# A change to a kernel

A Trainium2 kernel in raw Bass. Each change is traced through the code before it is run; then its result is given, and at the end why.

## The inputs

From the reference program:

~~~python
D_MODEL = 1024
BATCH = 1
SEQ = 1024
DEPTH = 2
DEC_BATCH = 8
DEC_SEQ = 8
PAST_LEN = 256
PAGE_SIZE = 128
N_A = DEPTH // 2
N_B = DEPTH - N_A
RET_HEADS = 8
RET_DK = D_MODEL // RET_HEADS
RET_DV = 2 * RET_DK
RET_QK_W = RET_HEADS * RET_DK
RET_V_W = RET_HEADS * RET_DV
RET_IN_W = 2 * RET_QK_W + 2 * RET_V_W
RET_CHUNK = 128
ROPE_BASE = 10000.0
SB_HEADS = 16
SB_DH = D_MODEL // SB_HEADS
SB_W = SB_HEADS * SB_DH
SB_IN_W = 2 * SB_W
SB_QBLOCK = 128
SB_BIAS_INIT = -6.0
EPS = 1e-6
kernel_name = "yoco_retention_stickbreaking_step"
F32 = jnp.float32
_drawn_inputs = setup_inputs
def setup_inputs(seed: int = 0) -> dict:
    key = jax.random.key(seed)
    ks = jax.random.split(key, 24)
    n_pages = PAST_LEN // PAGE_SIZE
    n_used = DEC_BATCH * n_pages
    n_pool = n_used + max(n_used // 4, 1)
    nrm = jax.random.normal
    page_table = jax.random.permutation(ks[0], n_pool)[:n_used].reshape(DEC_BATCH, n_pages).astype(jnp.int32)
    return {
        "x_prompt": nrm(ks[1], (BATCH, SEQ, D_MODEL), F32),
        "x_sample": nrm(ks[2], (DEC_BATCH, DEC_SEQ, D_MODEL), F32),
        "state_ret": 0.1 * nrm(ks[3], (N_A, DEC_BATCH, RET_HEADS, RET_DK, RET_DV), F32),
        "cache_k": nrm(ks[4], (n_pool, PAGE_SIZE, SB_HEADS, SB_DH), F32),
        "cache_v": nrm(ks[5], (n_pool, PAGE_SIZE, SB_HEADS, SB_DH), F32),
        "page_table": page_table,
        "c_prompt": nrm(ks[6], (BATCH, D_MODEL), F32),
        "c_sample": nrm(ks[7], (DEC_BATCH, D_MODEL), F32),
        "ada_w": nrm(ks[8], (DEPTH, D_MODEL, 3 * D_MODEL), F32) * D_MODEL ** -0.5,
        "ada_b": 0.01 * nrm(ks[9], (DEPTH, 3 * D_MODEL), F32),
        "norm_g": 1.0 + 0.05 * nrm(ks[10], (DEPTH, D_MODEL), F32),
        "ret_w_in": nrm(ks[11], (N_A, D_MODEL, RET_IN_W), F32) * D_MODEL ** -0.5,
        "ret_norm_g": 1.0 + 0.05 * nrm(ks[12], (N_A, RET_V_W), F32),
        "ret_w_out": nrm(ks[13], (N_A, RET_V_W, D_MODEL), F32) * RET_V_W ** -0.5,
        "kv_norm_g": 1.0 + 0.05 * nrm(ks[14], (D_MODEL,), F32),
        "w_kv": nrm(ks[15], (D_MODEL, 2 * SB_W), F32) * D_MODEL ** -0.5,
        "sb_q_g": 1.0 + 0.05 * nrm(ks[16], (N_B, SB_DH), F32),
        "sb_k_g": 1.0 + 0.05 * nrm(ks[17], (SB_DH,), F32),
        "sb_w_in": nrm(ks[18], (N_B, D_MODEL, SB_IN_W), F32) * D_MODEL ** -0.5,
        "sb_w_out": nrm(ks[19], (N_B, SB_W, D_MODEL), F32) * SB_W ** -0.5,
        "sb_bias": SB_BIAS_INIT + 0.5 * nrm(ks[20], (N_B, SB_HEADS), F32),
    }
def setup_inputs(seed=0):
    import zlib
    import numpy as np
    out = dict(_drawn_inputs(seed))
    spreads = {}
    factors = {'ret_norm_g': 2.675, 'sb_q_g': 42.999, 'sb_bias': 5.026}
    for name, (base, spread) in spreads.items():
        noise = np.random.default_rng([zlib.crc32(name.encode()), seed]).standard_normal(out[name].shape)
        drawn = base * np.exp(spread * noise) if base else spread * noise
        out[name] = __import__('jax').numpy.asarray(drawn.astype(out[name].dtype))
    for name, factor in factors.items():
        out[name] = (out[name] * factor).astype(out[name].dtype)
    return out
~~~

## The kernel

This version passes the check below. Parts that the changes do not touch are left out, as marked.

~~~python
import math
from contextlib import ExitStack
import concourse.bass as bass
from concourse import mybir
from concourse.alu_op_type import AluOpType as ALU
ACT = mybir.ActivationFunctionType
AX = mybir.AxisListType
F32 = mybir.dt.float32
F32R = mybir.dt.float32r
I32 = mybir.dt.int32
P = 128
D = 1024
KD = D // P
SEQ = 1024
NPT = SEQ // P
NT = NPT + 1
DB, DS = 8, 8
NS = DB * DS
# ... lines 19 to 22 left out
H = 8
DK, DV = 128, 256
AH = 16
# ... lines 26 to 31 left out
        def sem(name):
            made.append(nc.alloc_semaphore(f"{prefix}_{name}"))
            return made[-1]
# ... lines 35 to 62 left out
        at = nc.sbuf_base
# ... lines 64 to 84 left out
        first = FirstWeights(nc, "ao", t_in["sb_w_out"][0], KD)
# ... lines 86 to 89 left out
class Persistent:
    def __init__(self, nc, ctx, t_in):
        def sb(name, shape, dt=F32):
            return ctx.enter_context(nc.sbuf_tensor(name, shape, dt))
# ... lines 94 to 96 left out
        gate_at = nc.sbuf_base
        self.gate = sb("gate", [NC, 2, D])
        self.parts = nc.alloc_sbuf_tensor_at("kq_parts", [P, 2, NB // P, P], F32R, offset=gate_at)
        self.take = nc.alloc_sbuf_tensor_at("pa_take", [P, 4, NB], F32, offset=gate_at)
# ... lines 101 to 113 left out
        self.attended = nc.dram_tensor("attended", (D, NT * P), F32, kind="Internal").ap()
# ... lines 115 to 117 left out
        at = -(-nc.sbuf_base // 32) * 32
# ... lines 119 to 124 left out
    QKV = 2 * DK + DV
    def __init__(self, nc, loaded):
        QKV = self.QKV
        self.loaded = loaded
        self.at = at = at_top(nc, 2 * KD * (QKV + DV) * 4)
# ... lines 130 to 141 left out
def opening(nc, t_in, ps, h, head):
    ctx = ExitStack()
    with ctx:
        def sb(name, shape, dt=F32):
            return ctx.enter_context(nc.sbuf_tensor(f"op_{name}", shape, dt))
        sem = semaphores(nc, ctx, "op")
# ... lines 148 to 156 left out
        bias = sb("bias", [P, NB])
# ... lines 158 to 165 left out
        def bank(name, n=1):
            return ctx.enter_context(nc.psum_tensor(f"op_{name}", [P, n, NB], F32))
# ... lines 168 to 173 left out
        squared, rooted, inverted, scaled, turned, taken = (sem("squared"), sem("rooted"), sem("inverted"), sem("scaled"),
# ... lines 175 to 260 left out
        def _(dve):
# ... lines 262 to 277 left out
            def take(t):
                r = rows(t)
                dve.wait_ge(turned, t + 1)
                for n in range(2):
                    src = tr[:, 2 * (t % 2) + n, :].rearrange("p (k c) -> p k c", c=P)[:, :, 0:r]
                    dst = h.raw[:, 4 * n:4 * n + 4, t * P:t * P + r] if t < NPT else h.raw_s[:, 4 * n:4 * n + 4, :]
                    nc.vector.tensor_copy(dst, src).then_inc(taken, 1)
# ... lines 285 to 310 left out
def tile_preparation(nc, ps, sem, sets, x, xn, full, squares, small, tr, proj, xn_free, h_free):
# ... lines 312 to 321 left out
    def act_slot(act, n, s):
# ... lines 323 to 331 left out
        if n == 0 and s in unrated:
# ... lines 333 to 337 left out
            nc.scalar.activation(root[0:r, s:s + 1], ss[0:r, s:s + 1], ACT.Sqrt, scale=1.0 / D,
                                 bias=ps.eps[0:r]).then_inc(rooted, 1)
# ... lines 340 to 386 left out
def product(nc, dst, h_hi, h_lo, w_hi, w_lo, t, before=None):
# ... lines 388 to 423 left out
def retention_heads(nc, t_in, t_out, ps, h_in, w_of, first, ahead, block, sem):
    ctx = ExitStack()
    with ctx:
        def sb(name, shape, dt=F32):
            return ctx.enter_context(nc.sbuf_tensor(f"rt_{name}", shape, dt))
        h_hi, h_lo, h_raw, h_raw_s = h_in.hi, h_in.lo, h_in.raw, h_in.raw_s
        R = 2
        CR = 10
        QKV = 2 * DK + DV
# ... lines 433 to 436 left out
        state = sb("state", [P, DV])
# ... lines 438 to 450 left out
        rot = sb("rot", [P, R, 2, DK])
        k_hi = sb("k_hi", [P, R, DK], F32R)
        k_lo = sb("k_lo", [P, R, DK], F32R)
# ... lines 454 to 456 left out
        v_hi = sb("v_hi", [P, R, DV], F32R)
        v_lo, v = overlaid(nc, ctx, "rt_v_lo", "rt_v", [P, R, DV])
        q_hi = sb("q_hi", [P, R, P], F32R)
        q_lo = sb("q_lo", [P, R, P], F32R)
        qk_t = sb("qk_t", [P, R, 2, P])
        q_diag = sb("q_diag", [P, DB, NS])
        assert nc.sbuf_base >= ahead.gates_at, (nc.sbuf_base, ahead.gates_at)
        probs_hi = sb("probs_hi", [P, P], F32R)
        probs_lo, probs = overlaid(nc, ctx, "rt_probs_lo", "rt_probs", [P, P])
        state_hi = sb("state_hi", [P, DV], F32R)
        state_lo = sb("state_lo", [P, DV], F32R)
# ... lines 468 to 478 left out
        def bank(name, n=1):
            return ctx.enter_context(nc.psum_tensor(f"rt_{name}", [P, n, NB], F32))
        acc, acc_g = ahead.acc, bank("acc_g", 2)
        tr, sc, out, st = bank("tr"), bank("sc"), bank("out"), bank("st")
        consts = sem("consts")
# ... lines 484 to 486 left out
        taken, taken_g, rotated, turned = sem("taken"), sem("taken_g"), sem("rotated"), sem("turned")
        turned_out, scored, masked, attended = sem("turned_out"), sem("scored"), sem("masked"), sem("attended")
# ... lines 489 to 496 stand in the diff
        first_made, first_hi, first_lo = sem("first_made"), sem("first_hi"), sem("first_lo")
# ... lines 498 to 505 left out
        PARTS = NPT // 2
# ... lines 507 to 512 stand in the diff
        TURN_ORDER = [0, 1, NPT // 2, 2, 3]
# ... lines 514 to 582 left out
        def _(pool):
# ... lines 584 to 613 stand in the diff
        def _(pe):
            pe.sem_inc(projected, CR)
            pe.sem_inc(projected_g, 1)
            pe.sem_inc(attended, CR)
            pe.sem_inc(gate_made, 1)
            def turn(h, t):
                pe.wait_ge(rotated, after(h, t))
# ... lines 621 to 626 left out
            def score(h, t):
                r = rows(t)
                pe.wait_ge(turned_out, after(h, t))
                pe.wait_ge(masked, freed(h, t, 1))
                if t == 0:
# ... lines 632 to 642 stand in the diff
                        for c in range(4):
                            b, tokens = 4 * (c % 2) + 2 * (c // 2) + i, slice(32 * (c % 2), 32 * (c % 2) + 32)
# ... lines 645 to 669 stand in the diff
                        for g in range(4):
                            dst = (acc[:, 0], st[:, 0], acc[:, 1], tr[:, 0])[g]
                            part = slice(32 * g, 32 * (g + 1))
                            last = nc.tensor.matmul(dst[:, i * DV:(i + 1) * DV], k_own[part, i, :], v[part, t % R, :],
                                                    start=i == 0, stop=True, skip_group_check=True, tile_position=(32 * g, 0))
                last.then_inc(attended, 1)
# ... lines 676 to 697 left out
            def gate_part(h):
                pe.wait_ge(ada_loaded, (h + 1) * 16)
                pe.wait_ge(cond_s, h + 1)
                pe.wait_ge(masked, after(h, NPT))
                for c in range(4):
# ... lines 703 to 711 stand in the diff
                m = TURN_ORDER[n]
                if n == 0:
                    pe.wait_ge(new_ready, h + (CR + 1))
                else:
                    pe.wait_ge(o_out, h * TURNS + (n + 1))
                for t in range(2 * m, min(2 * m + 2, NT)):
                    pe.wait_ge(rated, after(h, t))
# ... lines 719 to 721 left out
                last.then_inc(o_turned, 1)
# ... lines 723 to 729 stand in the diff
                    def before(k, t=t):
# ... lines 731 to 738 left out
                    else:
                        product(nc, acc[:, t % 2, 0:QKV], h_hi, h_lo, w_hi, w_lo, t, before).then_inc(projected, 1)
                    if t:
                        turn(h, t - 1)
                    elif not first:
# ... lines 744 to 750 stand in the diff
                    else:
# ... lines 752 to 769 left out
            for k in range(first.KT):
                if k == 3:
                    turn_o(H - 1, TURNS - 1)
                a = ahead.a_raw[:, 0, k, :] if k < ahead.own else o_t[:, k - ahead.own, 0:P]
                nc.tensor.matmul(acc[:, 0, :], a, first.raw[:, k, :], start=k == 0, stop=k == first.KT - 1).then_inc(first_made, 1)
# ... lines 775 to 785 stand in the diff
                    src = acc[:, t % 2, :]
                else:
                    act.wait_ge(merged, h + 1)
                    src = qkv_s
# ... lines 790 to 805 stand in the diff
                if t == NPT:
# ... lines 807 to 813 stand in the diff
                r, src = rows(t), out[0:rows(t), 0, 0:DV]
                if t < NPT:
                    act.wait_ge(attended, after(h, t))
# ... lines 817 to 827 left out
            def split_g(h, q):
                act.wait_ge(g_loaded, (h + 1) * 16)
                nc.scalar.copy(g_hi[:, 4 * q:4 * q + 4, :], g_raw[:, 4 * q:4 * q + 4, :]).then_inc(g_hi_s, 1)
            def head(h, last, opens=False):
                for t in range(NT):
                    if t >= 3:
                        take_o(h, t - 3)
# ... lines 835 to 842 stand in the diff
                        split_samples()
                for t in range(NT):
                    if t < 3:
                        take_o(h, NT + t - 3)
                    if t == 3:
                        act.wait_ge(inverted, h + 1)
                        act.wait_ge(o_taken, after(h, NPT))
                        nc.scalar.activation(root[:], ss[:], ACT.Sqrt, scale=1.0 / DV, bias=ps.eps[:]).then_inc(rooted, 1)
# ... lines 851 to 857 stand in the diff
# ... lines 858 to 876 left out
            def fill_x(part, k):
                cols = slice(part * 2 * P, (part + 1) * 2 * P)
                nc.scalar.activation(h_raw[:, k, cols], h_raw[:, k, cols], ACT.Identity, scale=ps.gain[:, 0, k, 0:1],
                                     bias=ps.shift[:, 0, k, 0:1]).then_inc(h_full, 1)
# ... lines 881 to 900 left out
        def _(dve):
# ... lines 902 to 930 left out
            dve.sem_inc(own, own_n.up())
# ... lines 932 to 934 left out
            def gate_part(h):
                dve.wait_ge(gate_made, h + 2)
                for c in range(4):
# ... lines 938 to 946 stand in the diff
                halves = raw[0:r, t % R].rearrange("p n (a c) -> p n a c", a=2)
                table = sin[0:r, t].rearrange("p (a c) -> p a c", a=2)
                nc.vector.tensor_tensor(by_cos[0:r], raw[0:r, t % R], cos[0:r, t].unsqueeze(1).to_broadcast([r, 2, DK]), ALU.mult)
                for a in range(2):
                    last = nc.vector.tensor_tensor(by_sin[0:r, :, a * 64:(a + 1) * 64], halves[:, :, 1 - a, :],
                                                   table[:, a, :].unsqueeze(1).to_broadcast([r, 2, 64]), ALU.mult)
# ... lines 953 to 968 stand in the diff
                dve.wait_ge(rotated, after(h, NPT))
                for g in range(4):
                    part, b = slice(32 * (g % 2), 32 * (g % 2) + 32), 4 * (g % 2) + 2 * (g // 2)
                    last = nc.vector.tensor_tensor(k_own[32 * g:32 * (g + 1)], rot[part, NPT % R, 1, :].unsqueeze(1).to_broadcast([32, 2, DK]),
                                                   own_rows[part, b:b + 2].unsqueeze(2).to_broadcast([32, 2, DK]), ALU.mult)
                last.then_inc(k_own_s, 1)
            def join(h):
                dve.wait_ge(attended, after(h, NPT))
# ... lines 977 to 979 left out
            def update(h, t, opens):
                decay = tables[:, 0 if t < NPT else 1, 2, bass.ds(h, 1)]
                dve.wait_ge(attended, after(h, t))
# ... lines 983 to 995 stand in the diff
                    join(h)
                    for n, src in enumerate((acc[:, 0], acc[:, 1], st[:, 0], tr[:, 0])):
# ... lines 998 to 1002 left out
                    nc.vector.tensor_scalar(old[:], old[:], decay, None, ALU.mult).then_inc(new_ready, 1)
                    dve.sem_inc(state_ready, 1)
            def steps(h, s, opens):
# ... lines 1006 to 1012 stand in the diff
                nc.vector.tensor_tensor(w_lo[:, part, :], w_raw[:, part, :], w_hi[:, part, :].bitcast(F32),
                                        ALU.subtract).then_inc(w_lo_s, 1)
            def split_g(h, q):
                dve.wait_ge(g_hi_s, h * 2 + (q + 1))
                part = slice(4 * q, 4 * q + 4)
                nc.vector.tensor_tensor(g_lo[:, part, :], g_raw[:, part, :], g_hi[:, part, :].bitcast(F32),
                                        ALU.subtract).then_inc(g_lo_s, 1)
# ... lines 1020 to 1053 left out
            def head(h, last, opens=False):
                for t in range(NT):
# ... lines 1056 to 1058 left out
                    if t == NPT:
                        dve.wait_ge(projected, after(h, t))
                        dve.wait_ge(taken, h * NT + CR)
                        nc.vector.tensor_copy(qkv_s[:], acc[0:NS, t % 2, :]).then_inc(own, own_n.up())
                        dve.wait_ge(own, own_n.now())
                        nc.vector.tensor_tensor(qkv_s[:], qkv_s[:], acc[NS:P, t % 2, :], ALU.add).then_inc(merged, 1)
# ... lines 1065 to 1071 stand in the diff
                        split_samples()
                for t in range(NT):
                    if t:
                        steps(h, NT + t, opens)
# ... lines 1076 to 1119 left out
    def __init__(self, u, heads, c0, n, first, last, b=None):
        self.u, self.heads, self.c0, self.n, self.first, self.last, self.b = u, heads, c0, n, first, last, b
        self.scans = max(1, len(heads))
        self.wide = n * self.scans
        self.closes = heads[-1:] != (0,)
# ... lines 1125 to 1132 left out
        def sb(name, shape, dt=F32):
            nonlocal at
            made = nc.alloc_sbuf_tensor_at(f"sa_{name}", shape, dt, offset=at)
            at += -(-4 * math.prod(shape[1:]) // 32) * 32
            return made
# ... lines 1138 to 1144 left out
        self.bias = sb("bias", [P, 2])
# ... lines 1146 to 1161 left out
class PairBuffers:
    def __init__(self, nc):
        self.at = at = -(-nc.sbuf_base // 32) * 32
        def sb(name, shape, dt=F32):
            nonlocal at
            made = nc.alloc_sbuf_tensor_at(f"pa_{name}", shape, dt, offset=at)
            at += -(-4 * math.prod(shape[1:]) // 32) * 32
            return made
        self.parts = nc.alloc_sbuf_tensor_at("kq_parts_q", [P, 2, 2, NB // P, P], F32R, offset=at)
        self.k_t = sb("k_t0", [P, 2, SEQ], F32R)
        self.q_hi = sb("q_hi0", [P, 2, SEQ], F32R)
# ... lines 1173 to 1179 stand in the diff
        self.g_out = sb("g_out", [P, 2, NB])
        self.end = at
HEAD_LOADS = 12
def load_heads(sp, ps, pair, k_t, q_hi, q_lo, signal):
# ... lines 1184 to 1197 left out
        self.at = pairs.at
# ... lines 1199 to 1204 left out
        at = pairs.gates_at + SEQ * 4
# ... lines 1206 to 1208 left out
        at = pairs.queries_at + KD * SEQ * 4
# ... lines 1210 to 1216 left out
def attention(nc, t_in, t_out, ps, proj, first, sa, held, pairs, kq_stored, ctx, sem):
    with ctx:
        def sb(name, shape, dt=F32):
            return ctx.enter_context(nc.sbuf_tensor(f"pa_{name}", shape, dt))
        PAIRS = AH // 2
        UNITS = PAIRS * NPT
# ... lines 1223 to 1225 left out
        pieces = []
# ... lines 1227 to 1232 left out
        HALF = len(pieces) // 2
        at = HALF + 13 - 9
# ... lines 1235 to 1239 left out
        NPC = len(pieces)
# ... lines 1241 to 1243 left out
        ends = [max(p for p in range(NPC) if pieces[p].u == u) for u in range(UNITS)]
        def sums_done(p):
            return len([n for n in range(p + 1) if pieces[n].closes])
# ... lines 1247 to 1256 left out
        def keys_read(p):
            return [(in_small(p), hh, key_column(p) + 1, key_column(p) + pieces[p].n + 1) for hh in pieces[p].heads]
        def keys_written(p):
            return [(in_small(p), hh, key_column(p), key_column(p) + pieces[p].n) for hh in pieces[p].heads]
        def last_reader(p):
            if pieces[p].b is not None:
# ... lines 1263 to 1269 stand in the diff
        head_rows, bias = pairs.head_rows, pairs.bias
        w_t = sb("w_t", [P, WR, NB])
        v2 = sb("v2", [P, 2, NPT, 2 * DH])
        k_t = [pairs.k_t, sb("k_t1", [P, 2, SEQ], F32R)]
        q_hi = [pairs.q_hi, sb("q_hi1", [P, 2, SEQ], F32R)]
        q_lo = [pairs.q_lo, sb("q_lo1", [P, 2, SEQ], F32R)]
        take_after = sb("take", [P, TR - 4, NB])
# ... lines 1277 to 1280 left out
        def after(p):
            return after_small if in_small(p) else after_key
        def take(p):
            return ps.take[:, p % TR] if p % TR < 4 else take_after[:, p % TR - 4]
        def bank(name, n=1):
            return ctx.enter_context(nc.psum_tensor(f"pa_{name}", [P, n, NB], F32))
# ... lines 1287 to 1361 left out
        def wait_taken(engine, p):
            if on_vector(p):
# ... lines 1364 to 1369 stand in the diff
            for n, count in enumerate(KQ_STORES):
# ... lines 1371 to 1373 left out
        def _(sp):
# ... lines 1375 to 1408 left out
            def load_values(b):
                if b >= RING:
                    sp.wait_ge(attended, sums_done(sample_at[b - RING]))
# ... lines 1412 to 1415 left out
            load_g(0)
# ... lines 1417 to 1423 stand in the diff
                at = pieces[p]
# ... lines 1425 to 1497 left out
        def _(pe):
# ... lines 1499 to 1543 left out
            def turn_w(p):
                n = pieces[p].wide
                pe.wait_ge(weighed, p + 1)
                wait_turning(pe, "weights", p)
                dst = turning("weights", p)
                for b in range(n // P):
                    last = nc.tensor.transpose(dst[:, b * P:(b + 1) * P], take(p)[:, b * P:(b + 1) * P], ps.ident[:])
                if pieces[p].b is not None:
                    last = nc.tensor.transpose(dst[0:NS, NPG * P:(NPG + 1) * P], take(p)[:, PAST:NK], ps.ident[:])
                last.then_inc(w_turned, 1)
            def attend(p):
                at = pieces[p]
                wait_taken(pe, p)
# ... lines 1557 to 1564 stand in the diff
                if at.first and at.u % 4 == 0 and at.u >= NPT:
                    pe.wait_ge(out_taken, at.u // 4 - 1)
                if at.u % NPT == 0 and at.first:
                    pe.wait_ge(loaded["v"][pair % 2], 16 * (pair // 2 + 1))
                blocks = at.n // P
                for b in range(blocks):
                    for hh in range(2):
                        values = v2[:, pair % 2, at.c0 // P + b, hh * DH:(hh + 1) * DH]
                        if len(at.heads) == 2:
                            weights = w_t[:, p % WR, (hh * blocks + b) * P:(hh * blocks + b + 1) * P]
                        else:
                            weights = w_t[:, (p - 1 + hh) % WR, b * P:(b + 1) * P]
                        last = nc.tensor.matmul(out[hh * DH:(hh + 1) * DH, at.u // 4 % 2, t % 4 * P:(t % 4 + 1) * P], values,
                                                weights, start=at.first and b == 0, stop=at.last and b == blocks - 1,
                                                tile_position=(0, hh * DH))
                last.then_inc(attended, 1)
# ... lines 1581 to 1623 left out
            for p in range(NPC):
# ... lines 1625 to 1629 left out
                    turn_pages(*page_slots[p])
# ... lines 1631 to 1647 stand in the diff
            pe.wait_ge(sticks, NPC)
# ... lines 1649 to 1748 left out
        def _(dve):
# ... lines 1750 to 1819 left out
            def gate(u):
                pair, t = where(u)
                dve.wait_ge(attended, sums_done(ends[u]))
                if u % NPT < 4:
                    dve.wait_ge(loaded["g"][pair % 2], 16 * (pair // 2 + 1))
                own = g_t[:, pair % 2, t // 4 * NB:(t // 4 + 1) * NB]
                dst = held.own_raw[:, t // 4 * NB:(t // 4 + 1) * NB] if pair == PAIRS - 1 else own
                nc.vector.tensor_tensor(dst, out[:, u // 4 % 2, :], own, ALU.mult).then_inc(out_taken, 1)
# ... lines 1828 to 1836 stand in the diff
                    dve.wait_ge(g_stored[0], 16 * (NPT // 2))
# ... lines 1838 to 1841 left out
                    nc.vector.tensor_tensor(y, y, opened_s, ALU.mult).then_inc(s_opened, 1)
# ... lines 1843 to 1851 left out
            for p in range(NPC):
                if p:
# ... lines 1854 to 1861 stand in the diff
                    take_gates()
                if p - 1 in new_slots and new_slots[p - 1] == 2:
                    ready_samples()
                if sample_before(p, LAG + 2) is not None:
                    own_heads(sample_before(p, LAG + 2))
                if sample_before(p, LAG + 4) is not None:
                    gate_sample(sample_before(p, LAG + 4))
# ... lines 1869 to 1875 stand in the diff
                cols, hi = slice(t * P, (t + 1) * P), held.hi(t)
                nc.vector.tensor_tensor(held.lo[:, t - held.FIRST], held.raw[:, t - held.FIRST],
                                        hi[:, 0:held.LOADED].bitcast(F32), ALU.subtract)
                nc.vector.tensor_tensor(held.own_lo[:, cols], held.own_raw[:, cols],
                                        hi[:, held.LOADED].bitcast(F32), ALU.subtract).then_inc(a_lo_s, 1)
# ... lines 1881 to 1891 left out
def retained_out(nc, t_in, ps, first, x, rated, proj, ahead, kept, block, sem):
    ctx = ExitStack()
    with ctx:
        def sb(name, shape, dt=F32):
            return ctx.enter_context(nc.sbuf_tensor(f"ro_{name}", shape, dt))
# ... lines 1897 to 1932 left out
        def slot(n, k):
# ... lines 1934 to 2143 left out
def shared_kv_and_queries(nc, t_in, t_out, ps, x, rated, proj, pairs, kq_stored, handed, block, sem):
    ctx = ExitStack()
    with ctx:
        def sb(name, shape, dt=F32):
            return ctx.enter_context(nc.sbuf_tensor(f"kq_{name}", shape, dt))
# ... lines 2149 to 2166 left out
        tr = ctx.enter_context(nc.psum_tensor("kq_tr", [P, 4, NB], F32))
# ... lines 2168 to 2171 left out
        taken, squared, summed, rooted, normed, ready = (sem("taken"), sem("squared"), sem("summed"), sem("rooted"),
# ... lines 2173 to 2239 left out
        x_stored, gates_stored, consts = sem("x_stored"), sem("gates_stored"), sem("consts")
# ... lines 2241 to 2245 left out
        def _(sp):
# ... lines 2247 to 2252 left out
            for c, (w, n, _, _, _) in enumerate(chunks):
# ... lines 2254 to 2269 left out
                elif c == 3:
# ... lines 2271 to 2273 left out
                    sp.dma_start(full_flat[0:NC, 0:2 * D], t_in["ada_b"][1:2, 0:2 * D].to_broadcast([NC, 2 * D])).then_inc(bias_loaded, 16)
            sp.wait_ge(x_stored, 32)
            sp.wait_ge(gates_stored, 16)
# ... lines 2277 to 2283 stand in the diff
            sp.wait_ge(heads_loaded, 16 * HEAD_LOADS)
            sp.wait_ge(taken, len(steps))
# ... lines 2286 to 2349 left out
        def _(act):
# ... lines 2351 to 2356 left out
            for s, (c, t) in enumerate(steps):
# ... lines 2358 to 2363 left out
                if chunks[c][2] is not None:
# ... lines 2365 to 2376 left out
                    nc.scalar.activation(root[0:r, m % 2, :], ss[0:r, m % 2, :], ACT.Sqrt, scale=1.0 / DH,
                                         bias=ps.eps[0:r]).then_inc(rooted, 1)
# ... lines 2379 to 2395 left out
        def _(dve):
# ... lines 2397 to 2402 left out
            for s, (c, t) in enumerate(steps):
# ... lines 2404 to 2442 left out
                if s == ADA_ADD:
                    dve.wait_ge(ada_used, ADA_STEPS)
                    dve.wait_ge(bias_loaded, 16)
                    for n in range(2 * CG):
# ... lines 2447 to 2450 left out
                        if mid < c1:
                            gate = ps.gate[:, 1, mid - 2 * D:c1 - 2 * D]
                            last = nc.vector.tensor_tensor(gate, src[:, mid - c0:CW], gate, ALU.add)
                    last.then_inc(mod_added, 1)
                if s == ADA_ADD + 2:
# ... lines 2456 to 2458 left out
                    nc.vector.scalar_tensor_tensor(ps.gain[:, 2, :, :], m[:, 1], 1.0, ps.norm_g[:].unsqueeze(2).to_broadcast([P, KD, NC]),
                                                   ALU.add, ALU.mult).then_inc(mod_ready, 1)
                    dve.wait_ge(mod_ready, 1)
                if 3 <= t < 3 + SPLITS and c + 1 < len(chunks):
# ... lines 2463 to 2470 stand in the diff
                pool.wait_ge(parts_lo, m + 1)
# ... lines 2472 to 2513 left out
        at = at_top(nc, KT * NB * 4)
# ... lines 2515 to 2520 left out
    at = nc.sbuf_base
# ... lines 2522 to 2529 left out
        at = at_top(nc, 2 * NS * KD * 4 + 2 * SEQ * KD * 4 + 4 * KD * NB * 4)
        self.at = at
# ... lines 2532 to 2574 left out
        last = nc.tensor.matmul(dst, hi, w_lo, start=False, stop=t == NPT and k == KD - 1)
# ... lines 2576 to 2581 left out
def output(nc, t_in, t_out, ps, first, sa, held):
    ctx = ExitStack()
    with ctx:
        def sb(name, shape, dt=F32):
            return ctx.enter_context(nc.sbuf_tensor(f"ao_{name}", shape, dt))
        sem = semaphores(nc, ctx, "ao")
# ... lines 2588 to 2797 left out
    t_in = {name: nc.dram_tensor("in_" + name, a.shape, mybir.dt.from_np(a.dtype), kind="ExternalInput").ap()
            for name, a in arrays.items()}
# ... lines 2800 to 2803 left out
~~~

## The check

Each version is built for the chip and then run in the instruction-level simulator with its race detector on. The run must end, and the outputs must be finite and agree with the reference within bounds. A version can fail by a data race, a semaphore race, a deadlock, NaN or inf, wrong values, a read of memory that it has not written, or a refusal by the build. The simulator fills memory that was never written with NaN and refuses most reads of bytes that still belong to an earlier tile. The race detector takes semaphore waits and drains, with what follows from them, as order. Queue order serves between TensorE's matmuls and transposes, except in the row-tile case below; on another engine it does not order a compute instruction's write after an earlier compute instruction's read, whatever the distance. It also counts as data races, when nothing orders them, two engines on one PSUM bank and 32-partition quadrant, reads included; two matmuls from different row tiles of one tiling mode into one bank and quadrant; and two Pool instructions in which different Q7 cores both read or both write the same 16 partitions, the cores being counted from each operand's start partition. A wait on an engine's compute instruction covers its earlier compute instructions. Most reads of SBUF or PSUM bytes last written under another tensor's name are refused, padding included.

## Change 1, to the kernel above

~~~diff
--- before.py
+++ after.py
@@ -489,8 +489,7 @@
         o_taken, state_ready, new_ready = sem("o_taken"), sem("state_ready"), sem("new_ready")
         rooted, inverted, rated, cleared = sem("rooted"), sem("inverted"), sem("rated"), sem("cleared")
         state_stored, old_stored, o_stored = sem("state_stored"), sem("old_stored"), sem("o_stored")
-        raw_taken, v_lo_s, k_lo_s = sem("raw_taken"), sem("v_lo"), sem("k_lo")
-        q_lo_s, probs_lo_s, state_lo_s = sem("q_lo"), sem("probs_lo"), sem("state_lo")
+        raw_taken, rests = sem("raw_taken"), sem("rests")
         o_turned, o_out, last_stored = sem("o_turned"), sem("o_out"), sem("last_stored")
         own = sem("own")
         ahead_loaded, ahead_hi = sem("ahead_loaded"), sem("ahead_hi")
@@ -507,6 +506,12 @@
         H_READY = PARTS * KD + 1
         def after(h, t):
             return h * NT + (CR + t + 1)
+        PARTED = NPT - 1
+        def parted(opens, t):
+            return not opens and t < PARTED
+        PER_HEAD = 5 * PARTED - 2
+        def rests_by(h, t):
+            return (h - 1) * PER_HEAD + (5 * t + 3 if t else 3)
         GATES = 5
         G_PARTS = [(0, 0), (0, 1), (1, 0), None, (1, 1), (2, 0), (2, 1), (3, 0), (3, 1)]
         G_ENDS = {1: 0, 4: 1, 6: 2, 8: 3}
@@ -584,30 +589,30 @@
             nc.gpsimd.memset(q_diag[:], 0.0).then_inc(cleared, 1)
             def rest_of_state(h, t):
                 pool.wait_ge(state_ready, after(h, t))
-                nc.gpsimd.tensor_tensor(state_lo[:], state[:], state_hi[:].bitcast(F32), ALU.subtract).then_inc(state_lo_s, 1)
+                nc.gpsimd.tensor_tensor(state_lo[:], state[:], state_hi[:].bitcast(F32), ALU.subtract).then_inc(rests, 1)
             def rest_of_probs(h, t):
                 pool.wait_ge(masked, after(h, t))
-                nc.gpsimd.tensor_tensor(probs_lo[:], probs[:], probs_hi[:].bitcast(F32), ALU.subtract).then_inc(probs_lo_s, 1)
+                nc.gpsimd.tensor_tensor(probs_lo[:], probs[:], probs_hi[:].bitcast(F32), ALU.subtract).then_inc(rests, 1)
             def rest_of_q(h, t):
                 pool.wait_ge(turned_out, after(h, t))
                 nc.gpsimd.tensor_tensor(q_lo[:, t % R, :], qk_t[:, t % R, 0, :], q_hi[:, t % R, :].bitcast(F32),
-                                        ALU.subtract).then_inc(q_lo_s, 1)
+                                        ALU.subtract).then_inc(rests, 1)
             def rest_of_v(h, t):
                 pool.wait_ge(taken, after(h, t))
-                nc.gpsimd.tensor_tensor(v_lo[:, t % R, :], v[:, t % R, :], v_hi[:, t % R, :].bitcast(F32), ALU.subtract).then_inc(v_lo_s, 1)
+                nc.gpsimd.tensor_tensor(v_lo[:, t % R, :], v[:, t % R, :], v_hi[:, t % R, :].bitcast(F32), ALU.subtract).then_inc(rests, 1)
             def rest_of_k(h, t):
                 pool.wait_ge(rotated, after(h, t))
                 nc.gpsimd.tensor_tensor(k_lo[:, t % R, :], rot[:, t % R, 1, :], k_hi[:, t % R, :].bitcast(F32),
-                                        ALU.subtract).then_inc(k_lo_s, 1)
-            with pool.Fori(0, H) as h:
-                for t in range(NPT + 3):
-                    if 0 <= t - 3 < NPT - 1:
+                                        ALU.subtract).then_inc(rests, 1)
+            with pool.Fori(1, H) as h:
+                for t in range(PARTED + 2):
+                    if 0 < t - 1 < PARTED:
+                        rest_of_q(h, t - 1)
+                    if 0 <= t - 3 < PARTED - 1:
                         rest_of_state(h, t - 3)
-                    if 0 <= t - 2 < NPT:
+                    if 0 <= t - 2 < PARTED:
                         rest_of_probs(h, t - 2)
-                    if 0 < t - 1 < NPT:
-                        rest_of_q(h, t - 1)
-                    if t < NPT:
+                    if t < PARTED:
                         rest_of_v(h, t)
                         rest_of_k(h, t)
         @block.tensor
@@ -632,11 +637,11 @@
                     pe.wait_ge(gate_added, h + 1)
                 nc.tensor.matmul(sc[0:r, 0, 0:r], qk_t[:, t % R, 1, 0:r], qk_t[:, t % R, 0, 0:r],
                                  start=True, stop=True).then_inc(scored, 1)
-            def attend(h, t):
+            def attend(h, t, opens):
                 r, slot, into = rows(t), t % R, out[0:rows(t), 0, 0:DV]
-                pe.wait_ge(masked, after(h, t))
                 pe.wait_ge(o_taken, freed(h, t, 1))
                 if t == NPT:
+                    pe.wait_ge(masked, after(h, t))
                     pe.wait_ge(old_loaded, (h + 1) * 16)
                     pe.wait_ge(k_own_s, h + 1)
                     for i in range(2):
@@ -645,25 +650,27 @@
                             nc.tensor.matmul(out[32 * c:32 * (c + 1), 0, 0:DV], q_diag[:, b, tokens], old[:, b, :], start=i == 0,
                                              stop=i == 1 and c >= 2, tile_position=(0, 32 * c))
                     nc.tensor.matmul(into, probs[0:r, 0:r], v[0:r, slot, :], start=False, stop=True)
-                else:
-                    pe.wait_ge(v_lo_s, h * NPT + (t + 1))
-                    pe.wait_ge(probs_lo_s, h * NPT + (t + 1))
+                elif parted(opens, t):
+                    pe.wait_ge(rests, rests_by(h, t))
                     nc.tensor.matmul(into, probs_hi[:], v_hi[:, slot, :], start=True, stop=False)
                     nc.tensor.matmul(into, probs_hi[:], v_lo[:, slot, :], start=False, stop=False)
                     nc.tensor.matmul(into, probs_lo[:], v_hi[:, slot, :], start=False, stop=t == 0)
                     if t:
-                        pe.wait_ge(q_lo_s, h * (NPT - 1) + t)
-                        pe.wait_ge(state_lo_s, h * (NPT - 1) + t)
                         nc.tensor.matmul(into, q_hi[:, slot, :], state_hi[:], start=False, stop=False)
                         nc.tensor.matmul(into, q_hi[:, slot, :], state_lo[:], start=False, stop=False)
                         nc.tensor.matmul(into, q_lo[:, slot, :], state_hi[:], start=False, stop=True)
-                if t < NPT:
-                    pe.wait_ge(k_lo_s, h * NPT + (t + 1))
                     pe.wait_ge(state_ready, freed(h, t, 1) if t else h * NT + CR)
                     nc.tensor.matmul(st[:, 0, 0:DV], k_hi[:, slot, :], v_hi[:, slot, :], start=True, stop=False)
                     nc.tensor.matmul(st[:, 0, 0:DV], k_hi[:, slot, :], v_lo[:, slot, :], start=False, stop=False)
                     last = nc.tensor.matmul(st[:, 0, 0:DV], k_lo[:, slot, :], v_hi[:, slot, :], start=False, stop=True)
                 else:
+                    pe.wait_ge(masked, after(h, t))
+                    pe.wait_ge(state_ready, after(h, t - 1) if t else h * NT + CR)
+                    if t:
+                        nc.tensor.matmul(into, qk_t[:, slot, 0, :], state[:], start=True, stop=False)
+                    nc.tensor.matmul(into, probs[:], v[:, slot, :], start=t == 0, stop=True)
+                    last = nc.tensor.matmul(st[:, 0, 0:DV], rot[:, slot, 1, :], v[:, slot, :], start=True, stop=True)
+                if t == NPT:
                     pe.wait_ge(state_ready, after(h, NPT - 1))
                     pe.wait_ge(taken, after(h, NPT))
                     for i in range(2):
@@ -703,9 +710,9 @@
                     last = nc.tensor.matmul(sc[32 * c:32 * c + NC, 0, 0:DV], cond_now[:], ada_g[:, c * DV:(c + 1) * DV],
                                             start=True, stop=True, tile_position=(0, 32 * c))
                 last.then_inc(gate_made, 1)
-            def later_steps(h, s):
+            def later_steps(h, s, opens):
                 if 0 <= s - 3 < NT:
-                    attend(h, s - 3)
+                    attend(h, s - 3, opens)
                 if 0 < s - 2 < NT:
                     score(h, s - 2)
             def turn_o(h, n):
@@ -723,7 +730,7 @@
             def head(h, first=False):
                 pe.wait_ge(new_ready, h + CR)
                 for t in range(NT):
-                    later_steps(h, t)
+                    later_steps(h, t, first)
                     pe.wait_ge(taken, freed(h, t, 2))
                     if t == NPT:
                         pe.wait_ge(h_lo_s, H_READY)
@@ -744,7 +751,7 @@
                         turn_o(h - 1, TURNS - 1)
                 pe.wait_ge(g_lo_s, (h + 1) * 2)
                 for t in range(NT):
-                    later_steps(h, NT + t)
+                    later_steps(h, NT + t, first)
                     if G_PARTS[t] is None:
                         pe.wait_ge(taken_g, h * GATES + 2)
                         sample_gates().then_inc(projected_g, 1)
@@ -775,11 +782,10 @@
         @block.scalar
         def _(act):
             act.sem_inc(taken, CR)
-            act.sem_inc(raw_taken, CR)
             act.sem_inc(taken_g, 1)
             act.sem_inc(turned_out, CR)
             act.sem_inc(o_taken, CR)
-            def take(h, t):
+            def take(h, t, opens):
                 r, kind = rows(t), 0 if t < NPT else 1
                 if t < NPT:
                     act.wait_ge(projected, after(h, t))
@@ -790,16 +796,16 @@
                 act.wait_ge(rotated, freed(h, t, R))
                 act.wait_ge(attended, freed(h, t, R))
                 nc.scalar.copy(v[0:r, t % R, :], src[0:r, 2 * DK:QKV])
+                if t == NPT:
+                    nc.scalar.copy(v[NS:P, t % R, :], src[0:r, 2 * DK:QKV])
                 for n in range(2):
                     last = nc.scalar.activation(raw[0:r, t % R, n, :], src[0:r, n * DK:(n + 1) * DK], ACT.Copy,
                                                 scale=tables[0:r, kind, n, bass.ds(h, 1)])
-                last.then_inc(raw_taken, 1)
-                if t == NPT:
-                    last = nc.scalar.copy(v[NS:P, t % R, :], src[0:r, 2 * DK:QKV])
-                else:
+                if parted(opens, t):
+                    last.then_inc(raw_taken, 1)
                     last = nc.scalar.copy(v_hi[:, t % R, :], src[:, 2 * DK:QKV])
                 last.then_inc(taken, 1)
-            def turn_out(h, t):
+            def turn_out(h, t, opens):
                 r = rows(t)
                 act.wait_ge(turned, h * NT + (t + 1))
                 act.wait_ge(attended, freed(h, t, R))
@@ -807,7 +813,7 @@
                     nc.scalar.copy(diagonal(q_diag, DB, NS, DS), tr[:, 0, 0:NS].rearrange("p (b i) -> p b i", i=DS))
                 src = tr[:, 0, 0:2 * P].rearrange("p (n c) -> p n c", n=2)[:, :, 0:r]
                 last = nc.scalar.copy(qk_t[:, t % R, :, 0:r], src)
-                if 0 < t < NPT:
+                if t and parted(opens, t):
                     last = nc.scalar.copy(q_hi[:, t % R, :], tr[:, 0, 0:P])
                 last.then_inc(turned_out, 1)
             def take_o(h, t):
@@ -835,8 +841,8 @@
                     if t in (2, 3):
                         split_g(h, t - 2)
                     if t:
-                        turn_out(h, t - 1)
-                    take(h, t)
+                        turn_out(h, t - 1, opens)
+                    take(h, t, opens)
                     if opens and t < 2 * (PARTS - 1):
                         split_x(t // 2 + 1, (t % 2) * 4, (t % 2) * 4 + 4)
                     elif opens and t == 2 * (PARTS - 1):
@@ -851,7 +857,7 @@
                     if not last and 4 <= t < 8:
                         split_w(h + 1, t - 4)
                     if t == 0:
-                        turn_out(h, NT - 1)
+                        turn_out(h, NT - 1, opens)
                     if t == 4:
                         act.wait_ge(merged_g, h + 1)
                         nc.scalar.activation(g_s, g_s, ACT.Silu).then_inc(taken_g, 1)
@@ -938,9 +944,12 @@
                     gate = ps.gate[:, 0, c * DV:(c + 1) * DV]
                     last = nc.vector.tensor_tensor(gate, sc[32 * c:32 * c + NC, 0, 0:DV], gate, ALU.add)
                 last.then_inc(gate_added, 1)
-            def rotate(h, t):
+            def rotate(h, t, opens):
                 r = rows(t)
-                dve.wait_ge(raw_taken, after(h, t))
+                if parted(opens, t):
+                    dve.wait_ge(raw_taken, (h - 1) * PARTED + (t + 1))
+                else:
+                    dve.wait_ge(taken, after(h, t))
                 dve.wait_ge(attended, freed(h, t, R))
                 dve.wait_ge(rotated, freed(h, t, 1))
                 dve.wait_ge(own, own_n.now())
@@ -953,16 +962,16 @@
                 last.then_inc(own, own_n.up())
                 dve.wait_ge(own, own_n.now())
                 last = nc.vector.tensor_tensor(rot[0:r, t % R], by_cos[0:r], by_sin[0:r], ALU.add)
-                if t < NPT:
+                if parted(opens, t):
                     last = nc.vector.tensor_tensor(k_hi[:, t % R, :], by_cos[:, 1], by_sin[:, 1], ALU.add)
                 last.then_inc(rotated, 1)
-            def mask(h, t):
+            def mask(h, t, opens):
                 r = rows(t)
                 dve.wait_ge(scored, h * NT + (t + 1))
                 table = causal[:, 0:P] if t < NPT else causal[0:NS, P:P + NS]
                 dve.wait_ge(attended, freed(h, t, 1))
                 last = nc.vector.tensor_tensor(probs[0:r, 0:r], sc[0:r, 0, 0:r], table, ALU.mult)
-                if t < NPT:
+                if parted(opens, t):
                     last = nc.vector.tensor_tensor(probs_hi[:], sc[:, 0, 0:P], table, ALU.mult)
                 last.then_inc(masked, 1)
             def spread_k(h):
@@ -983,13 +992,14 @@
                 if t == 0:
                     if not opens:
                         dve.wait_ge(state_stored, h * 16)
-                    nc.vector.tensor_scalar(state_hi[:], st[:, 0, 0:DV], decay, None, ALU.mult)
+                    if parted(opens, t + 1):
+                        nc.vector.tensor_scalar(state_hi[:], st[:, 0, 0:DV], decay, None, ALU.mult)
                     nc.vector.tensor_scalar(state[:], st[:, 0, 0:DV], decay, None, ALU.mult).then_inc(state_ready, 1)
                 elif t < NPT:
                     dve.wait_ge(state_ready, after(h, t - 1))
                     nc.vector.tensor_tensor(state_sum[:], st[:, 0, 0:DV], state[:], ALU.add).then_inc(own, own_n.up())
                     dve.wait_ge(own, own_n.now())
-                    if t < NPT - 1:
+                    if parted(opens, t + 1):
                         nc.vector.tensor_scalar(state_hi[:], state_sum[:], decay, None, ALU.mult)
                     nc.vector.tensor_scalar(state[:], state_sum[:], decay, None, ALU.mult).then_inc(state_ready, 1)
                 else:
@@ -1006,7 +1016,7 @@
                 if 0 <= s - 3 < NT:
                     update(h, s - 3, opens)
                 if 0 <= s - 2 < NT:
-                    mask(h, s - 2)
+                    mask(h, s - 2, opens)
             def split_w(h, q):
                 dve.wait_ge(w_hi_s, h * 4 + (q + 1))
                 part = slice(2 * q, 2 * q + 2)
@@ -1065,7 +1075,7 @@
                         steps(h, NT, opens)
                     if t == 0 and not opens:
                         take_turned(h - 1, TURNS - 1)
-                    rotate(h, t)
+                    rotate(h, t, opens)
                     if opens and t < 2 * (PARTS - 1):
                         split_x(t // 2 + 1, (t % 2) * 4, (t % 2) * 4 + 4)
                     elif opens and t == 2 * (PARTS - 1):
@@ -1173,7 +1183,6 @@
         self.gates_at = at
         self.g_t = sb("g_t", [P, 2, SEQ])
         self.head_rows = sb("head_rows", [AH, P])
-        self.bias_row = sb("bias_row", [P, AH])
         self.bias = sb("bias", [P, 2, AH])
         self.queries_at = at
         self.q_lo = sb("q_lo0", [P, 2, SEQ], F32R)
@@ -1263,7 +1272,7 @@
                 return max([q for q in range(p) if pieces[q].b is not None], default=None)
             return max([q for q in range(p) if pieces[q].b is None for (*h, a, b) in keys_read(q)
                         for (*g, c, d) in keys_written(p) if h == g and a < d and c < b], default=None)
-        LAG, TR, WR, KR = 3, 5, 4, 3
+        LAG, TR, WR, KR = 3, 5, 5, 3
         sb("pairs", [P, (pairs.end - pairs.at) // 4])
         assert nc.sbuf_base == pairs.end
         g_out, g_t = pairs.g_out, pairs.g_t
@@ -1364,6 +1373,19 @@
                 engine.wait_ge(w_taken_v, len([n for n in range(p + 1) if on_vector(n)]))
             else:
                 engine.wait_ge(w_taken_a, len([n for n in range(p + 1) if not on_vector(n)]))
+        batches, held_back = {}, []
+        for p, at in enumerate(pieces):
+            if at.b is not None and held_back:
+                batches[held_back[-1] + LAG + 1] = held_back
+                held_back = []
+            if at.closes:
+                held_back = held_back + [p]
+            if at.b is not None or len(held_back) == (2 if p < HALF else 1) or at.closes and at.last and at.u % 4 == 3:
+                batches[p + LAG + 1] = held_back
+                held_back = []
+        attend_step = {p: step for step, batch in batches.items() for p in batch}
+        gate_step = {attend_step[ends[u]] + 1: u for u in range(3, UNITS, 4)}
+        assert len(attend_step) == sums_done(NPC - 1) and len(gate_step) == UNITS // 4
         def sample_before(p, lag):
             return pieces[p - lag].b if p >= lag else None
         def kq_landed(engine):
@@ -1417,7 +1439,7 @@
             load_pair(1)
             load_v(1)
             load_g(1)
-            v_slots = {ends[NPT * pair - 1] + 4: pair + 1 for pair in range(1, PAIRS - 1)}
+            v_slots = {ends[NPT * pair - 1] + 5: pair + 1 for pair in range(1, PAIRS - 1)}
             g_slots = {ends[NPT * pair - 1] + 8: pair + 1 for pair in range(1, PAIRS - 1)}
             turned_at = {max(p for p in page_slots if page_slots[p][0] == b) + 1: b for b in range(DB)}
             for p in range(NPC):
@@ -1557,8 +1579,6 @@
                 if at.b is not None:
                     attend_sample(p, at.b)
                     return
-                if not at.closes:
-                    return
                 if len(at.heads) == 1:
                     wait_taken(pe, p - 1)
                 pair, t = where(at.u)
@@ -1631,17 +1651,18 @@
                 project(slices_before(p, 0), slices_before(p, 1))
                 if p >= LAG:
                     turn_w(p - LAG)
-                if p >= LAG + 1:
-                    attend(p - LAG - 1)
+                for q in batches.get(p, ()):
+                    attend(q)
                 project(slices_before(p, 1), slices_before(p + 1, 0))
                 if p == G_END + 2:
                     turn_gates()
                 if sample_before(p, LAG + 3) is not None:
                     fold(sample_before(p, LAG + 3))
-            for p in range(NPC, NPC + LAG):
-                turn_w(p - LAG)
-                attend(p - LAG - 1)
-            attend(NPC - 1)
+            for p in range(NPC, NPC + LAG + 1):
+                if p < NPC + LAG:
+                    turn_w(p - LAG)
+                for q in batches.get(p, ()):
+                    attend(q)
             pe.wait_ge(next_loaded, 16)
             pe.wait_ge(ahead_loaded, 16 * (NPT - held.FIRST))
             pe.wait_ge(out_taken, 2 * PAIRS - 1)
@@ -1828,9 +1849,9 @@
                 if u % NPT == NPT - 1:
                     dve.wait_ge(out_taken, u // 4 + 1)
                     dve.sem_inc(gated, 1)
-            def gate_at(p):
-                if pieces[p].u is not None and p == ends[pieces[p].u] and pieces[p].u % 4 == 3:
-                    gate(pieces[p].u)
+            def gate_at(step):
+                if step in gate_step:
+                    gate(gate_step[step])
             def finish_gates(t):
                 if t == NPT:
                     dve.wait_ge(made, NT)
@@ -1854,8 +1875,7 @@
                     scan(p - 1)
                 if p >= LAG:
                     take_w(p - LAG)
-                if p >= LAG + 2:
-                    gate_at(p - LAG - 2)
+                gate_at(p)
                 for t in steps_done_at(p):
                     finish_gates(t)
                 if p == G_END + 3:
@@ -1869,7 +1889,7 @@
             scan(NPC - 1)
             for p in range(NPC - LAG, NPC):
                 take_w(p)
-            for p in range(NPC - LAG - 2, NPC):
+            for p in range(NPC, NPC + LAG + 3):
                 gate_at(p)
             def rest_a(t):
                 dve.wait_ge(a_hi_s, t - held.FIRST)
@@ -2277,7 +2297,7 @@
             sp.wait_ge(parts_stored[2], 16 * K_TURNS)
             for n in range(2):
                 sp.wait_ge(parts_stored[n], 16 * NPT // 2)
-            sp.dma_start(pairs.bias_row[:], t_in["sb_bias"].to_broadcast([P, AH])).then_inc(consts, 16)
+            sp.dma_start(pairs.bias[:, 0], t_in["sb_bias"].to_broadcast([P, AH])).then_inc(consts, 16)
             for n in range(2):
                 sp.wait_ge(parts_stored[n], 16 * len(Q_CHUNKS) * NPT // 2)
             load_heads(sp, ps, 0, pairs.k_t, pairs.q_hi, pairs.q_lo, heads_loaded)
@@ -2463,8 +2483,7 @@
                     split(c + 1, t - 3)
                 if c == GATES and t == AHEAD_AT:
                     dve.wait_ge(consts, 16)
-                    nc.vector.tensor_copy(pairs.bias[:, 0], pairs.bias_row[:])
-                    nc.vector.tensor_scalar(pairs.bias[:, 1], pairs.bias_row[:], -1.0, None, ALU.mult)
+                    nc.vector.tensor_scalar(pairs.bias[:, 1], pairs.bias[:, 0], -1.0, None, ALU.mult)
         @block.gpsimd
         def _(pool):
             def store_parts(s, m):
~~~

### Trace

1. The diff, in order.
 - Sems `v_lo_s, k_lo_s, q_lo_s, probs_lo_s, state_lo_s` become one sem, `rests`.
 - `PARTED`, `parted`, `PER_HEAD` and `rests_by` are added.
 - Pool: all five rests increment `rests`. The loop is `Fori(1, H)`, t in range(9), with q moved to the front.
 - PE `attend`: `masked` is now waited only for unparted tiles. Parted tiles wait on `rests_by`. Unparted tiles use fp32 `probs`, `v`, `qk_t`, `state`, `rot`.
 - ACT `take` and `turn_out`: the hi parts are made only if parted. The `raw_taken` preset goes.
 - DVE `rotate`, `mask`, `update`: the same gating.
 - Attention: `bias_row` is removed, `WR` goes 4 to 5, `batches` and `gate_step` are added, and a v slot moves from +4 to +5.
 - `pairs.bias[:, 0]` is loaded directly and its negation is made from it.

2. Totals of `rests`. PARTED = 8 - 1 = 7. Per head, Pool runs v for 0..6 (7), k for 0..6 (7), probs for 0..6 (7), q for 1..6 (6) and state for 0..5 (6). The sum is 33, and `PER_HEAD = 5 * PARTED - 2` = 33. The base `(h - 1) * PER_HEAD` fits a loop that starts at h = 1. Head totals agree.

3. Order within a head, from `for t in range(PARTED + 2)`:
 - trip 0: v0 = 1, k0 = 2.
 - trip 1: v1 = 3, k1 = 4 (q needs `0 < t - 1`, so none).
 - trip 2: q1 = 5, probs0 = 6, v2 = 7, k2 = 8.
 - trip 3: q2 = 9, state0 = 10, probs1 = 11, v3 = 12, k3 = 13.
 - trip 4: q3 = 14, state1 = 15, probs2 = 16, v4 = 17, k4 = 18.
 - trip 7: v and k have ended at 14 in all. q6, state4 and probs5 bring the count to 14 + 6 + 5 + 6 = 31.
 - trip 8: state5 = 32, probs6 = 33.

4. Does `rests_by(h, t)` cover what `attend(h, t)` reads? For head 1, the formula `5 * t + 3 if t else 3` gives 3, 8, 13, 18, 23, 28, 33. Tile 0 reads `probs_lo`, whose rest is increment 6, yet the wait is 3. That value is met by v0, k0, v1. Tile 1 needs state0 = 10 and probs1 = 11, and the wait is 8. Tile 2 needs 16, and the wait is 13. Tile 5 needs 31, and the wait is 28. Only tile 6 matches, 33 against 33. The formula is three low for tiles 0 to 5. It would fit an order v, k, probs with no skew, which the loop does not have.

5. Could another wait before the read cover it? `attend` first has `pe.wait_ge(o_taken, freed(h, t, 1))`, which concerns the previous tile's output. The old lines `pe.wait_ge(masked, after(h, t))` and `pe.wait_ge(probs_lo_s, ...)` are gone for parted tiles. In `later_steps`, `attend(h, s - 3)` precedes `score(h, s - 2)`. `score(h, t)` waits for `masked` of tile t - 1, so `score` of tile 1, which would wait for mask 0, is issued after `attend(h, 0)` in the same step. `score` of tile 0, one step earlier, waits for `masked` only of the tile before it.

6. In the trip of score 0, the waits on PE before attend 0 include `taken, freed(h, t, 2)` before the product and `rotated, after(h, t - 1)` inside `turn`. At PE trip 2 the turn is of tile 1, so `rotated` covers DVE's rotate 1. `steps(h, s)` masks tile s - 2, so mask 0 belongs to step 2, after rotate 1. `taken` at that trip is of tile 0. Neither reaches mask 0. The printed ACT side gives no later wait either: `take` of tile t waits for `rotated` and `attended` two tiles back. The lines around `before` that are left out concern the projection's h and w parts as far as the printed names show.

7. What does the wait of 3 carry in clock terms? Pool's v1 waited on `taken` of tile 1, k0 on `rotated` of tile 0. Neither follows from DVE's `masked` of tile 0. So DVE's write `nc.vector.tensor_tensor(probs_hi[:], sc[:, 0, 0:P], table, ALU.mult)` and PE's read `nc.tensor.matmul(into, probs_hi[:], v_hi[:, slot, :], ...)` have no wait between them. Pool's write of `probs_lo` (increment 6) and PE's read of it are in the same position. The Trainium skill's overview says engines run in parallel and synchronise only through semaphores.

8. A knock-on: DVE's `update(h, 1)` writes `state` after `attended` of tile 1, formerly ordered behind Pool's read of `state` through `state_lo_s`. With a wait of 8 and state0 at 10, that read is no longer behind `attended` either.

9. Is it a semaphore race instead? Every increment of `rests` comes from Pool in one fixed sequence, and the wait simply names too early a one. Deadlock? Each threshold is at or below a count Pool reaches, so the low values do not block. NaN or an unwritten read at head 1? `probs_hi` is first written there, since head 0 opens unparted. PE puts part of a product and a turn between score 0 and attend 0, so mask 0 has probably run by then in time. The missing order remains.

10. Head 0, reached first. Tiles are unparted: `attend` waits `masked` and `state_ready, after(h, t - 1)`. The `masked` chain passes through `scored` and `turned_out`, which ACT issues after `take` of that tile, covering `v` and `qk_t`, and `rotated` covers `rot`. At t = 0 the `probs` matmul has `start=t == 0`; at later tiles the `qk_t` matmul opens the bank. `rotate` waits `taken` there, whose increment sits on the last raw activation. No fault at head 0.

11. `raw_taken` from head 1: ACT adds 7 per head, and the wait is `(h - 1) * PARTED + (t + 1)`, 1 to 7 at head 1. It fits without the preset.

12. Attention. A flush before a sample piece uses key `held_back[-1] + LAG + 1`, a step not otherwise taken, so attends keep piece order and `sums_done` still counts them. The waits on `w_t` slots are left out. The bias DMA signals `consts`, which DVE waits for before the negation. The extra `w_t` row costs 2 KiB per partition; the total cannot be formed from the printed lines.

13. Weighing. The `rests` shortfall occurs in heads 1 to 7 on tiles 0 to 5, independent of schedule, and comes in the retention stage, before attention. The race detector should flag `probs_hi` or `probs_lo` at head 1, tile 0. The forecast is a data race, with an unwritten read as a small alternative if PE happens to run early.

Verdict before the run: it fails with a data race (chance of passing: 4 in 100).

### Result

The version failed with a data race.

~~~text
RaceCondition: Single-core race (core 0)
READ(rt_probs_hi) without proper synchronization with prior op WRITE(rt_probs_hi) which is DVE instruction #208, but this READ is only synchronized with DVE instructions through #206.
Prior Instruction I-2987 : DVE TensorTensor out=[dt.float32r@rt_probs_hi_set:[[128, 128], [1, 128]]] in=[dt.float32@rt_sc_set:[[512, 128], [1, 128]], dt.float32@rt_causal_set:[[192, 128], [1, 128]]] op=AluOpType.mult  update:S[rt_masked]++1
Current Instruction I-1370 :  PE Matmult wait:S[rt_rests]>=R[PE_tmp_1367] out=[dt.float32@rt_out_set:[[512, 128], [1, 256]]] in=[dt.float32r@rt_v_hi_set:[[512, 128], [1, 256]], dt.float32r@rt_probs_hi_set:[[128, 128], [1, 128]]] start_tensor_calc=True stop_tensor_calc=False tile_size=(128, 128) tile_position=(0, 0) 
~~~

## Trying a fix

Step 4 found this. The message's `S[rt_rests]` wait precedes the PE read of `rt_probs_hi`; the read is synchronized with DVE only through #206, while #208 writes those bytes. `rests_by` must reach the skewed Pool order: 6, 11, 16, 21, 26, 31, then 33.

~~~diff
--- before.py
+++ after.py
@@ -512,5 +512,5 @@
         PER_HEAD = 5 * PARTED - 2
         def rests_by(h, t):
-            return (h - 1) * PER_HEAD + (5 * t + 3 if t else 3)
+            return (h - 1) * PER_HEAD + min(5 * t + 6, PER_HEAD)
         GATES = 5
         G_PARTS = [(0, 0), (0, 1), (1, 0), None, (1, 1), (2, 0), (2, 1), (3, 0), (3, 1)]
~~~

Each threshold now includes `rest_of_probs(h, t)`, so Pool's wait for `masked` orders `probs_hi`, and `attended` again covers Pool's reads. The wait also needs `rest_of_q(h, t + 1)`, whose turn PE issued one step before, so no deadlock cycle appears. The message came from a run, so the build accepted the buffers. The main risk is a fault hidden in attention, where the batched attends meet left-out waits on `w_t` slots. Chance of passing: 80 in 100.

The patched version passed the check.

The pass confirms that the thresholds reach the increments PE needs, and that the attention risk named in the forecast did not show; the patched version was not run on a chip. The patch cures the fault. It gives up no part of the change: `rests` stays one semaphore, and each wait names that tile's own probs rest. The raised waits of tiles 1 to 5 had no run of their own.

## Why change 1 failed

The rule comes from the Trainium skill's overview: engines run in parallel and are ordered only by semaphores. A wait on a merged counter therefore orders a read only if its threshold reaches the last increment that the read needs. Before the change, `pe.wait_ge(masked, after(h, t))` and the wait on `probs_lo_s` protected these reads. A chip could read stale or half-written probabilities; this was not run.

The trace in hindsight. Step 4 decided it, and step 3's order gave it the positions. Step 5's "`score` of tile 0, one step earlier" has no printed support: `later_steps` scores only where `0 < s - 2`, so tile 0 is scored in left-out lines. Steps 6 and 9 build on that, and step 9's "has probably run by then in time" is a guess about time, while the message speaks only of order. Step 8's second hazard, the write of `state` against Pool's read at increment 10, was not reported by the first run; in the patched version tile 1 waits for 11, which covers that read. The pass of the patched version leaves no checker fault in the `raw_taken` counts of step 11 or the attention hunks of step 12.

To carry over. When several semaphores of one engine are merged into a single counter, list that engine's increments in issue order, skew included, and compare each reader's threshold with the position of the last increment it needs; matching per-head totals say nothing about the tiles in between.
